# A change to a kernel

A Trainium2 kernel in Tile. Each change is traced through the code before it is run; then its result is given, and at the end why.

## The inputs

From the reference program:

~~~python
D_MODEL = 1024
BATCH = 1
SEQ = 128
DEPTH = 2
DEC_BATCH = 1
DEC_SEQ = 1024
PAST_LEN = 128
GRID_W = 64
N_ATT = (DEPTH + 1) // 2
N_CONV = DEPTH // 2
H_DIFF = 4
DH_DIFF = 64
DIFF_QK = H_DIFF * 2 * DH_DIFF
DIFF_V = H_DIFF * 2 * DH_DIFF
H_MLA = 8
Q_LORA = 256
KV_LORA = 128
QK_NOPE = 64
QK_ROPE = 32
V_MLA = 64
ATT_IN = 2 * DIFF_QK + DIFF_V + Q_LORA + KV_LORA + QK_ROPE
ATT_SPLITS = [DIFF_QK, 2 * DIFF_QK, 2 * DIFF_QK + DIFF_V, 2 * DIFF_QK + DIFF_V + Q_LORA,
              2 * DIFF_QK + DIFF_V + Q_LORA + KV_LORA]
ATT_OUT = DIFF_V + H_MLA * V_MLA
CONV_CH = 512
CONV_WIDTH = 31
POOL_CH = 512
POOL_WINDOWS = (2, 4, 8, 16)
POOL_GROUPS = len(POOL_WINDOWS)
POOL_GC = POOL_CH // POOL_GROUPS
CONV_IN = 2 * CONV_CH + POOL_CH
CONV_OUT = CONV_CH + POOL_CH
D_FF = 4 * D_MODEL
ROPE_BASE = 10000.0
Q_BLOCK = 128
NORM_EPS = 1e-5
DEEPNORM_ALPHA = (2 * DEPTH) ** 0.25
DEEPNORM_BETA = (8 * DEPTH) ** -0.25
kernel_name = 'hybrid_diffattn_mla_conformer_pool_dit'
~~~

The reference program's inputs, by name, type and shape:

~~~text
x_prompt: float32 [1, 128, 1024]
x_sample: float32 [1, 1024, 1024]
cache_diff_k: float32 [1, 1, 128, 4, 128]
cache_diff_v: float32 [1, 1, 128, 4, 128]
cache_mla_ckv: float32 [1, 1, 128, 128]
cache_mla_krope: float32 [1, 1, 128, 32]
c: float32 [1, 1024]
c_ctx: float32 [1024]
w_ada: float32 [2, 1024, 6144]
b_ada: float32 [2, 6144]
ln_mix_g: float32 [2, 1024]
ln_mix_b: float32 [2, 1024]
ln_mlp_g: float32 [2, 1024]
ln_mlp_b: float32 [2, 1024]
w_mlp_in: float32 [2, 1024, 4096]
w_mlp_out: float32 [2, 4096, 1024]
w_att_in: float32 [1, 1024, 1952]
w_uq: float32 [1, 256, 768]
w_ukv: float32 [1, 128, 1024]
q_norm_g: float32 [1, 256]
kv_norm_g: float32 [1, 128]
lam_q1: float32 [1, 64]
lam_k1: float32 [1, 64]
lam_q2: float32 [1, 64]
lam_k2: float32 [1, 64]
diff_norm_g: float32 [1, 128]
w_att_out: float32 [1, 1024, 1024]
w_conv_in: float32 [1, 1024, 1536]
conv_w: float32 [1, 31, 512]
conv_b: float32 [1, 512]
conv_norm_g: float32 [1, 512]
conv_norm_b: float32 [1, 512]
w_pool: float32 [1, 4, 128, 128]
pool_scale: float32 [1, 512]
w_conv_out: float32 [1, 1024, 1024]
~~~

## The kernel

This version passes the check below. Parts that the changes do not touch are left out, as marked.

~~~python
import math
from contextlib import ExitStack, contextmanager
import numpy as np
import concourse.bass as bass
import concourse.tile as tile
from concourse import mybir
from concourse.masks import make_identity
from concourse._compat import with_exitstack
F32 = mybir.dt.float32
F32R = mybir.dt.float32r
AF = mybir.ActivationFunctionType
ALU = mybir.AluOpType
# ... lines 13 to 28 left out
CW = 31
PADL = 15
POOLW = (2, 4, 8, 16)
def rope_table():
# ... lines 33 to 38 left out
    for half in (16, 8):
        r, c = ang(row, half).astype(np.float64), ang(col, half).astype(np.float64)
        outs.append(np.concatenate([np.cos(r), np.cos(r), np.cos(c), np.cos(c)], 1))
        outs.append(np.concatenate([-np.sin(r), np.sin(r), -np.sin(c), np.sin(c)], 1))
    return np.concatenate(outs, 1).astype(np.float32)
def pool_table():
    out = np.zeros((4, 4, 8), np.float32)
    for g, w in enumerate(POOLW):
        for e, (n, t0) in enumerate(((SEQ_S, 0), (SEQ_S, SEQ_S - 8), (P, 0), (P, P - 8))):
            t = np.arange(t0, t0 + 8)
            lo = np.maximum(t - w // 2, 0)
# ... lines 50 to 56 stand in the diff
    PE, ACT, DVE, POOL, SP = nc.tensor, nc.scalar, nc.vector, nc.gpsimd, nc.sync
    ST = {"a": ACT, "p": POOL, "s": SP}[CFG["st"]]
    LD = {"a": ACT, "p": POOL, "s": SP}[CFG["ld"]]
    dbg = dbg or {}
    def hi(eng, out, src):
        if eng == "a":
            ACT.copy(out, src)
        elif eng == "p":
            POOL.tensor_scalar(out, src, 1.0, 0.0, op0=ALU.mult, op1=ALU.add)
        else:
            DVE.tensor_copy(out, src)
    def lo(eng, out, src, h):
# ... lines 69 to 76 left out
    class Pipe:
        def __init__(self):
            self.gens = []
        def add(self, g, skip=0):
            if next(g, self) is not self:
                self.gens.append([g, skip])
        def step(self):
            left = []
            for it in self.gens:
# ... lines 86 to 89 left out
                left.append(it)
# ... lines 91 to 94 left out
    def run_all(g):
        for _ in g:
            pass
    class Order:
# ... lines 99 to 101 left out
        def __init__(self, bufs, rings={}):
# ... lines 103 to 110 left out
        def has(self, op):
            for b in op["take"]:
                if b in self.free:
                    if self.free[b] < op["take"].count(b):
                        return False
                else:
                    _, r, ids, _ = self.slots(b)
# ... lines 118 to 120 left out
        def take(self, op):
            for b in op["take"]:
# ... lines 123 to 135 left out
        def add(self, eng, ns, fn, deps=(), take=(), give=(), prio=None):
            op = dict(eng=eng, ns=ns, fn=fn, need=[d for d in deps if d is not None], take=take, give=give,
                      prio=(len(self.ops) if prio is None else prio, len(self.ops)), end=None)
            self.ops.append(op)
            return op
        def ready(self, op):
# ... lines 142 to 144 left out
        def emit(self, spare=None):
            todo = {}
            for op in sorted(self.ops, key=lambda p: p["prio"]):
                todo.setdefault(op["eng"], []).append(op)
            until = {e: 0 for e in todo}
            now, done, left = 0, [], len(self.ops)
            while left:
# ... lines 152 to 156 left out
                for e, ops in todo.items():
                    if until[e] > now:
                        later.append(until[e])
                        continue
                    for op in ops[: self.AHEAD]:
                        at = self.ready(op)
                        if at is None:
                            continue
                        if at > now:
                            later.append(at)
                            continue
                        if any(b in short for b in op["take"]) or not self.has(op):
                            short.update(op["take"])
# ... lines 170 to 177 left out
                    self.take(op)
                    op["end"] = until[e] = now + op["ns"]
                    done.append(op)
                    later.append(op["end"])
                    op["fn"]()
                if spare:
                    later.append(now + 100)
# ... lines 185 to 193 left out
    big = ctx.enter_context(tc.tile_pool(name="big", bufs=6))
    rawp = ctx.enter_context(tc.tile_pool(name="rawp", bufs=2))
    def raw_tile(name):
        return rawp.tile([P, 1024], F32, tag="raw", name=name)
    def phase(es, side):
        def mk(nm, b, **k):
            if "space" not in k:
                k["side"] = side
            return es.enter_context(tc.tile_pool(name=nm, bufs=b, reuse_waits="tile", **k))
        return mk
    wcount = [0]
    def load_w(src, pool, mid=None, engs=("a", "v"), name="w", keep=None, kept=None):
        n = wcount[0]
        wcount[0] += 1
        raw = raw_tile(f"raw{n}")
# ... lines 209 to 211 left out
        hi(engs[0], w[:, 0], raw)
        if kept is not None:
            SP.dma_start(out=w[:, 1].bitcast(F32), in_=kept)
        else:
            lo(engs[1], w[:, 1], raw, w[:, 0])
# ... lines 217 to 281 left out
        DVE.tensor_tensor(out=lpr, in0=lq[:, 0::2, :], in1=lq[:, 1::2, :], op=ALU.mult)
        ls = sp.tile([P, 2], F32, name="ls")
        DVE.tensor_reduce(out=ls, in_=lpr, axis=AX.X, op=ALU.add)
        le = sp.tile([P, 2], F32, name="le")
        ACT.activation(le, ls, AF.Exp)
        DVE.tensor_tensor(out=lam, in0=le[:, 0:1], in1=le[:, 1:2], op=ALU.subtract)
        DVE.tensor_scalar(lam, lam, float(LAM_INIT), None, op0=ALU.add)
# ... lines 289 to 292 left out
    def ada(l, s, h, sp, psm, pst, engs, raws=None, rb=3, ab_=1, between=None):
        c0 = s * D + h * 512
        def raw_half(name):
            return raws.tile([P, 1024], F32, tag="raw", bufs=rb, name=name) if raws else raw_tile(name)
# ... lines 297 to 302 left out
        for k2 in range(4):
# ... lines 304 to 308 left out
            for _ in range(CFG["bt"]) if between else ():
# ... lines 310 to 332 left out
        for c in range(2) if off_pe else ():
            parts = raw_half(f"ap{l}{s}{h}{c}").rearrange("p (i n) -> p i n", i=2).bitcast(F32R)
            hi("a", parts[:, 0], acc[:, c])
            lo(CFG["qe"][2], parts[:, 1], acc[:, c], parts[:, 0])
            for i in range(2):
                PE.matmul(ps[:2, :], pick[:, c, :], parts[:, i], start=c == 0 and i == 0 and not on_pe, stop=c == 1 and i == 1)
        am = sp.tile([P, 512], F32, tag="am", bufs=ab_, name=f"am{l}{s}{h}")[:2]
        hi(CFG["qe"][3], am, ps[:2, :])
# ... lines 341 to 348 left out
        DVE.tensor_tensor(out=mt[:, :, 4 * h : 4 * h + 4], in0=pt[:, :8].rearrange("p (k c) -> p c k", k=4), in1=b, op=ALU.add)
# ... lines 350 to 355 left out
    ab = {}
    def make_ab(key, l, s_sh, s_sc, ln):
        A = const.tile([P, 2, KD], F32, name=f"A{key}")
        B = const.tile([P, 2, KD], F32, name=f"B{key}")
        DVE.tensor_scalar(A, mods[l, s_sc], 1.0, None, op0=ALU.add)
# ... lines 361 to 368 left out
        ab[key] = (A, B)
    def make_xm(key, n, src, tmp, pst, engs=("p", "v"), xb=3):
        A, B = ab[key]
        xh = big.tile([P, KD, 384], F32R, tag="big", name=f"xh_{key}{n}")
        xl = big.tile([P, KD, 384], F32R, tag="big", name=f"xl_{key}{n}")
        segs = [(0, 384, 0)] if n < 2 else [(0, 256, 0), (256, 384, 1)]
        for k in range(KD):
# ... lines 376 to 378 left out
            t = tmp.tile([P, 384], F32, tag="xt", bufs=xb, name=f"xm_{key}{n}{k}")
            for s0, s1, c in segs:
                ACT.activation(t[:, s0:s1], ps[:, s0:s1], AF.Identity, scale=A[:, c, k : k + 1], bias=B[:, c, k : k + 1])
            hi(engs[0], xh[:, k, :], t)
            lo(engs[1], xl[:, k, :], t, xh[:, k, :])
# ... lines 384 to 388 left out
        st = sp.tile([P, 2, 6], F32, tag="bst", name=f"bst{i}")
# ... lines 390 to 431 left out
        DVE.tensor_tensor(out=t1, in0=src, in1=cos, op=ALU.mult)
# ... lines 433 to 439 left out
    def load_section(wpl, c0, n, raws=None, engs=("a", "v")):
        out = []
        for k2 in range(4):
            i = wcount[0]
            wcount[0] += 1
            raw = raws.tile([P, 1024], F32, tag="raw", bufs=8, name=f"raw{i}") if raws else raw_tile(f"raw{i}")
            rv = raw.rearrange("p (m n) -> p m n", m=2)[:, :, :n]
            SP.dma_start(out=rv, in_=a["w_att_in"][0][k2 * 256 : (k2 + 1) * 256, c0 : c0 + n].rearrange("(m p) n -> p m n", p=P))
            for m in range(2):
                w = wpl.tile([P, 2, 512], F32R, tag="w", name=f"wa{i}{m}")
                hi(engs[0], w[:, 0, :n], rv[:, m])
                lo(engs[1], w[:, 1, :n], rv[:, m], w[:, 0, :n])
                out.append(w)
        return out
    def att_in_phase(x, es, wpl, ws):
        with es:
# ... lines 456 to 460 left out
            late = phase(first, "left")("ai_late", 1)
# ... lines 462 to 471 left out
            wuq = late.tile([P, 2, 2, 768], F32R, name="wuq")
            for k in range(2):
                raw = tmp.tile([P, 1024], F32, tag="qs", name=f"rawuq{k}")
                SP.dma_start(out=raw[:, :768], in_=a["w_uq"][0, k * P : (k + 1) * P, :])
                hi("a", wuq[:, 0, k, :], raw[:, :768])
                lo("v", wuq[:, 1, k, :], raw[:, :768], wuq[:, 0, k, :])
            wkv = late.tile([P, 2, 2, 512], F32R, name="wkv")
# ... lines 479 to 491 left out
            def mla_v(t, slot):
                c0 = {**{i: i * P for i in range(NS)}, "ctx": SEQ_S, "prompt": TOK}[slot]
                ps = psu.tile([P, 512], F32, tag="mm", name=f"mv{slot}")
                mm3(ps, [ckvT[:, i, c0 : c0 + P] for i in range(2)], [wkv[:, i, 1, :] for i in range(2)], True, True)
                if slot == "prompt":
                    vmp = tmp.tile([P, 512], F32, tag="stg", bufs=CFG["stg"], name="vmp")
# ... lines 498 to 511 left out
            ck = tmp.tile([P, 512], F32, tag="stg", bufs=CFG["stg"], name="ck")
            SP.dma_start(out=ck, in_=a["cache_diff_k"][0, 0].rearrange("t h d -> t (h d)"))
            cv = tmp.tile([P, 512], F32, tag="stg", bufs=CFG["stg"], name="cv")
# ... lines 515 to 521 left out
            kc = tmp.tile([P, 512], F32, tag="stg", bufs=CFG["stg"], name="kc")
# ... lines 523 to 537 left out
            kpp = late.tile([P, P], F32, name="kpp")
            def project(ws, t, n, name):
                ps = (psu if name == "sec_q" and t % 2 else psm).tile([P, 512], F32, tag="mm", name=f"{name}{t}")
# ... lines 541 to 543 left out
            def sec_a(t, ps):
# ... lines 545 to 590 left out
                for hf in range(2):
                    pq = psu.tile([P, 512], F32, tag="mm", name=f"uq{t}{hf}")
                    for k in range(2):
                        mm3(pq[:, :384], [cq[:, i, k * P : (k + 1) * P] for i in range(2)],
                            [wuq[:, i, k, hf * 384 : (hf + 1) * 384] for i in range(2)], k == 0, k == 1)
                    ACT.activation(qs[:, hf * 4 : hf * 4 + 4, 0:96], pq[:, :384].rearrange("p (h e) -> p h e", h=4), AF.Copy, scale=-(96 ** -0.5))
# ... lines 597 to 602 left out
                for hf in range(2):
                    pq = pst.tile([P, 512], F32, tag="t", name=f"qmt{t}{hf}")
# ... lines 605 to 612 left out
                        st = tmp.tile([P, 512], F32, tag="stg", bufs=CFG["stg"], name=f"qmp{hf}")
# ... lines 614 to 634 left out
                    so = tmp.tile([P, 4, P], F32, tag="stg", bufs=CFG["stg"], name=f"{nm}o{t}{g}")
# ... lines 636 to 651 left out
                    kp = tmp.tile([P, 512], F32, tag="stg", bufs=CFG["stg"], name="kprm")
# ... lines 653 to 660 left out
                so = tmp.tile([P, 512], F32, tag="stg", bufs=CFG["stg"], name=f"pro{slot}")
                DVE.tensor_copy(so, pt)
                ST.dma_start(out=pd_d[:, slot, :], in_=so)
            def sec_v(t, ps):
# ... lines 665 to 668 left out
                else:
                    vp = tmp.tile([P, 512], F32, tag="stg", bufs=CFG["stg"], name="vprm")
# ... lines 671 to 674 left out
            def sec_q(t, ps):
                qv = qx.tile([P, 512], F32, tag="qraw", name=f"qraw{t}")
                ACT.activation(qv, ps, AF.Copy, scale=-0.125)
                if t < NS:
                    rq = tmp.tile([P, 8, 64], F32, tag="rop", name=f"rq{t}")
# ... lines 680 to 696 left out
                    ps = psu.tile([P, 512], F32, tag="mm", name=f"mk{pair}{n}")
# ... lines 698 to 702 left out
                ps = psu.tile([P, 512], F32, tag="mm", name=f"mkp{pair}")
# ... lines 704 to 712 left out
            qx = pool("ai_qx", CFG["qx"])
# ... lines 714 to 723 left out
    def attention_phase():
        ot = [[big.tile([P, KD, 384], F32R, tag="big", name=f"o{part}{n}") for part in range(2)] for n in range(3)]
        with ExitStack() as es:
# ... lines 727 to 730 left out
            vp = pool("at_v", 2)
# ... lines 732 to 736 left out
            def o_parts(k, rows, tok0, n, eh, el, f32src):
                done = 0
                while done < n:
                    c, off = divmod(tok0 + done, 384)
                    m = min(n - done, 384 - off)
                    oh, ol = ot[c][0][rows, k, off : off + m], ot[c][1][rows, k, off : off + m]
# ... lines 743 to 837 left out
            class PromptDiff(Prompt):
# ... lines 839 to 849 left out
                def plan(self, od, pr, after):
# ... lines 851 to 854 left out
                    def out():
                        self.ou = ep.tile([P, TOK], F32, tag="e", name="pdou")[:, :512]
                        DVE.tensor_copy(self.ou, self.po)
                    def parts(f):
                        for h in range(HD):
                            o_parts(h, slice(0, P), SEQ_S, P, "a" if f else None, None if f else "v", self.ou[:, h * P : (h + 1) * P])
# ... lines 861 to 882 left out
                        def out(g=g):
                            self.f = sp.tile([P, 2, P], F32, tag="pmv", bufs=1, name=f"pmv{g}")
                            for j in range(2):
                                ACT.copy(self.f[64 * j : 64 * j + 64], self.po[:64].rearrange("p (a j n) -> p j a n", a=2, j=2)[:, j])
# ... lines 887 to 891 left out
            class Unit:
# ... lines 893 to 904 left out
                def plan_tr(self, od, pr, ready, av_ns):
# ... lines 906 to 916 left out
                    if self.j:
                        for g in range(3):
                            a = od.add("pe", av_ns[g], lambda g=g: self.av(g), self.pair.ends if g == 0 else [a],
                                       take=("t",) if g == 0 else (), give=("pt", "pt"), prio=pr + pri["AV"] + g)
# ... lines 921 to 942 left out
            class DiffUnit(Unit):
# ... lines 944 to 950 left out
                def plan(self, od, n):
# ... lines 952 to 960 left out
                    if self.j:
                        o = od.add("a", 330, self.out, [self.last_av], give=("t",), prio=pr + self.pri["O"])
                        self.pair.head.outs.append(o)
                        if self.pr == 3:
                            hd = self.pair.head
                            w = DiffNorm(lambda: hd.ou, SEQ_S, self.h, lambda: hd.sums).plan(od, hd.outs, pr + self.pri["N"])
                            od.add("p", 4600, lambda: o_put(self.h, slice(0, P), 0, None, SEQ_S, ("p", "p"), hd.ou), [w], prio=pr + self.pri["N"] + 205)
# ... lines 968 to 998 left out
                def out(self):
                    pr, hd = self.pr, self.pair.head
                    ACT.copy(hd.ou[:, pr * 256 : (pr + 1) * 256], self.pair.po[:, :256])
            class MlaUnit(Unit):
                pri = CFG["mpri"]
                lo_pool = CFG["mlp"]
# ... lines 1005 to 1008 left out
                def plan(self, od, n):
                    pr = 100 * n
                    sc = []
                    for c in range(3):
                        sc.append(od.add("pe", 519, lambda c=c: self.score(c), sc[-1:], take=("s",) if c == 0 else (), prio=pr + self.pri["S"] + c))
                    self.scored = sc[-1]
                    mx = od.add("v", 1350, self.maxes, sc, prio=pr + self.pri["MX"])
                    ex = od.add("a", 1420, self.exps, [mx], take=("e",), give=("s",), prio=pr + self.pri["EX"])
                    self.plan_tr(od, pr, ex, (710, 710, 710))
                    if self.j:
                        hd = self.pair.head
                        o = od.add("a", 370, self.out0, [self.last_av], prio=pr + self.pri["O"])
                        hd.outs.append(od.add("v", 430, self.out1, [o], give=("t",), prio=pr + self.pri["O"] + 1))
                        if self.pr == 3:
                            hd.norm_plan(od, pr + self.pri["N"])
# ... lines 1024 to 1050 left out
            class Head:
# ... lines 1052 to 1067 left out
                def norm_plan(self, od, pr):
                    w = od.add("v", 170, self.recips, self.outs, prio=pr)
                    w = od.add("v", 1300, self.diag, [w], take=("e",), prio=pr + 1)
                    for c in range(2):
                        b = od.add("pe", 870, lambda c=c: self.spread(c), [w], take=("t",), give=("e",) if c else (), prio=pr + 2 + c)
# ... lines 1073 to 1078 left out
            def load_head(i):
                hd = heads[i]
                hd.sums = sp.tile([P, 8], F32, tag="sums", bufs=3, name=f"sums{i}")
                if i < HD:
# ... lines 1083 to 1090 left out
                    hd.v = vp.tile([P, NK, 2, P], F32R, tag="v", name=f"v{h}")
                    SP.dma_start(out=hd.v.bitcast(F32), in_=vd_d[:, h])
                    hd.ou = raw_tile(f"ou{h}")
                else:
# ... lines 1095 to 1102 left out
                    if h % 2 == 0:
                        vt[0] = vp.tile([P, 2, NK, 2, 64], F32R, tag="v", name=f"vm{h}")
# ... lines 1105 to 1108 left out
            for i in range(HD + HM):
                for pr in range(4):
# ... lines 1111 to 1113 left out
                    pairs.append(p)
# ... lines 1115 to 1136 left out
            for prompt, n in zip((PromptDiff(), PromptMla()), CFG["pn"]):
# ... lines 1138 to 1140 left out
            with tc.manual_schedule(engines={mybir.EngineType.PE, mybir.EngineType.Activation, mybir.EngineType.DVE, mybir.EngineType.Pool}):
                od.emit()
        return ot
    def out_phase(l, ot, w_name, x_first, key, before=None):
        with ExitStack() as es:
# ... lines 1146 to 1151 left out
            def load(wpl, k):
                w[k] = load_w(a[w_name][0, k * P : (k + 1) * P, :], wpl, engs=("a", CFG["wo"][ks.index(k)]), name="wo")
            def product(t):
                pp = psm if l == 0 or t % 3 < 2 else psx
                pss = [pp.tile([P, 512], F32, tag="mm", name=f"op{l}{t}{h}") for h in range(2)]
# ... lines 1157 to 1161 left out
            if l == 0:
# ... lines 1163 to 1168 left out
                for i, k in enumerate(ks):
                    load(wp if i < 4 else wpl, k)
# ... lines 1171 to 1189 left out
            def tail(t, pss):
# ... lines 1191 to 1203 left out
                norm_tile(r, sp, f"o{l}{t}", on_act=CFG["op_act"])
                ST.dma_start(out=xres_d[t], in_=r)
                rs[t] = r
                if t % 3 == 2:
                    yield
                    x.append(make_xm(key, t // 3, rs, tmp, pst, engs=CFG["op_xm"], xb=CFG["oxb"]))
            for t in range(NT):
                pss = first[t] if t in first else product(t)
                if l == 0 and t in CFG["oa"]:
                    pipe.add(ada(0, 5, CFG["oa"].index(t), adp, (psa, "t"), (psa, "t"), CFG["ae"][3], adp), CFG["al"])
# ... lines 1214 to 1217 left out
    def mlp_phase(l, x, key, uy=None, cvs=None):
        last = l == 1
        NCH = FF // 256
        LAG = CFG["lag"] if uy else NCH
        with ExitStack() as es:
# ... lines 1223 to 1226 left out
            hp = pool("ml_h", 1)
# ... lines 1228 to 1238 left out
            for i in range(4):
                hp.tile([P, 2, 2, 384], F32R, tag=f"h{3 - i if l else i}", name=f"h{l}_{i}")
            turn = [0]
            def next_pool():
                turn[0] += 1
                return wl if turn[0] % 3 == 1 else wp
# ... lines 1245 to 1256 left out
            def m1(c, n, w):
                ht = hp.tile([P, 2, 2, 384], F32R, tag=f"h{hcount[0] % 4}", name=f"h{l}{c}{n}")
                hcount[0] += 1
                for m in range(2):
                    ps = ps1.tile([P, 512], F32, tag="mm", name=f"m1{l}{c}{n}{m}")
                    for k in range(KD):
                        wt = w[k // 4]
                        cols = slice((k % 4) * 256 + m * P, (k % 4) * 256 + (m + 1) * P)
                        mm3(ps[:, :384], [wt[:, i, cols] for i in range(2)], [x[n][i][:, k, :] for i in range(2)], k == 0, k == KD - 1)
# ... lines 1266 to 1271 left out
            RQ = CFG["rq"][l]
            def m2(c, t, hw, gs=None, quarters=None):
# ... lines 1274 to 1276 left out
                for h in range(2):
                    hs = slice(h * 512, (h + 1) * 512)
                    ps = ps2.tile([P, 512], F32, tag="mm", name=f"m2{l}{c}{t}{h}")
# ... lines 1280 to 1292 left out
            for n in range(3):
                with prio(CFG["m1_prio"][n]):
# ... lines 1295 to 1319 left out
            def finish(t, lt):
                dst = (o["y_sample"][0, t * P : (t + 1) * P, :] if t < NS else o["y_prompt"][0]) if last else xres_d[t]
                if last and t in CFG["fin_v"]:
# ... lines 1323 to 1330 left out
                if last:
                    (POOL if t < CFG["fin_pool"] else DVE).tensor_tensor(out=y[t], in0=y[t], in1=lt[:, 0, :], op=ALU.mult)
                    POOL.tensor_tensor(out=y[t], in0=y[t], in1=lt[:, 1, :], op=ALU.add)
                ST.dma_start(out=dst, in_=y[t])
            adas = [(*ls, h) for ls in (((1, 5),) if last else ((1, 0), (1, 1), (1, 2), (1, 3), (1, 4))) for h in range(2)]
# ... lines 1336 to 1344 left out
            for c in range(NCH - 1):
                if adas:
                    pipe.add(ada(*adas.pop(0), adp, (pst, "t"), (pst, "t"), CFG["ae"][2]))
                elif c == RQ and not last:
# ... lines 1349 to 1360 left out
                if end:
                    w2n = load2(c + 1)
                    if last:
                        tl = big.tile([P, 3, D], F32, tag="big", name="tail")
# ... lines 1365 to 1370 left out
                for n in range(3 if c < LAG else 2):
# ... lines 1372 to 1376 left out
                    if end:
                        hw.append((hts.pop((c + 1, n)), w2n))
                    if end and n == 2:
                        prompt_residual(xr8)
                    for t in CFG["eo"] if end and n == 2 else range(3 * n, 3 * n + 3):
# ... lines 1382 to 1386 left out
                    if end:
# ... lines 1388 to 1391 left out
                        if gp is None and not uy:
                            gp = hp.tile([P, 1536], F32, tag=f"h{3 * (c + 1) % 4}", name="gp")[:, :D]
                            load_bc(gp, gate_d[l, 5][1])
                        if not last:
                            x_next.append(make_xm(key, n, y, tmp, pst, engs=CFG["xm_engs"] if n < 2 else CFG["xm_last"]))
# ... lines 1397 to 1401 left out
            for c in range(LAG, NCH, 2):
# ... lines 1403 to 1406 left out
                for _ in range(CFG["ci"][(c - LAG) // 2]):
# ... lines 1408 to 1420 left out
                if end:
                    gp = hp.tile([P, 1536], F32, tag=f"h{hcount[0] % 4}", name="gp")[:, :D]
                    load_bc(gp, gate_d[l, 5][1])
                    prompt_residual(load_xr8())
                for t in CFG["eo"] if end else range(6, NT):
# ... lines 1426 to 1428 left out
            x_next.append(make_xm(key, 2, y, tmp, pst, engs=CFG["xm_last"]))
# ... lines 1430 to 1437 left out
    def conv_begin(cvs, i, x, w, psp, tmp, uy):
# ... lines 1439 to 1442 left out
        for n in range(2):
            pss = []
            for e in range(2):
                ps = psp.tile([P, 512], F32, tag="mm", name=f"ci{i}{n}{e}")
                for k in range(KD):
                    mm3(ps[:, :384], [w[e][:, h, k * P : (k + 1) * P] for h in range(2)], [x[n][h][:, k, :] for h in range(2)], k == 0, k == KD - 1)
                pss.append(ps)
                if e == 0:
                    sg = tmp.tile([P, 384], F32, tag="xt", bufs=3, name=f"csg{i}{n}")
                    ACT.activation(sg, ps[:, :384], AF.Sigmoid)
            for c0, m, d0 in pieces(n, PADL):
                DVE.tensor_tensor(out=u[:, d0 : d0 + m], in0=pss[1][:, c0 : c0 + m], in1=sg[:, c0 : c0 + m], op=ALU.mult)
        with prio(CFG["tapp"]):
            for j in range(CFG["tt"][i]):
# ... lines 1457 to 1464 left out
    def conv_phase(x, cvs, uyes):
# ... lines 1466 to 1472 left out
        if CFG["cvo"]:
            cp = pool("cv_c", 2)
        if not CFG["cvo"]:
# ... lines 1476 to 1485 left out
        Order.CHAIN = CFG["chain"]
        od = Order({}, {"raw": 2, "w": 4, "mm": 4, "sg": 3, "tap": 3, "cn": 3, "k": 2, "wdg": 2, "l": 2})
        def load(src, mid, lo_eng, pri, name):
            box = {}
            def dma():
                box["raw"] = raw = raw_tile(f"raw{name}")
                SP.dma_start(out=raw.rearrange("p (m n) -> p m n", m=mid), in_=src)
                box["w"] = wp.tile([P, 2, 1024], F32R, tag="w", name=name)
            w = d = box["op"] = od.add("sp", 2500, dma, take=("raw", "w"), prio=pri)
            w = od.add("a", 1050, lambda: hi("a", box["w"][:, 0], box["raw"]), [w], prio=pri)
            w = od.add(lo_eng, 1130 if lo_eng == "v" else 2300, lambda: lo(lo_eng, box["w"][:, 1], box["raw"], box["w"][:, 0]), [w], give=(("raw", d),), prio=pri)
            return box, w
        def proj(box, n, nm, ready, pri, give=()):
            def fn():
                box[nm, n] = ps = psm.tile([P, 512], F32, tag="mm", name=f"cv{nm}{n}")
                w = box["w"]
                for k in range(KD):
                    mm3(ps[:, :384], [w[:, i, k * P : (k + 1) * P] for i in range(2)], [x[n][i][:, k, :] for i in range(2)], k == 0, k == KD - 1)
            return od.add("pe", 3850, fn, ready + late[n], take=("mm",), give=give, prio=pri)
        late = [[], [], [od.add("x", CFG["late"], lambda: None)]]
        dgs, zs, gated, wrs, win, done, tabs = {}, {}, {}, {}, {}, {}, {}
        last = [None] * 3
        def conv_in(i, pri):
            (bg, rg), (ba, ra) = [load(W[:, c * P : (c + 1) * P].rearrange("(k p) n -> p k n", p=P), KD, CFG["clo"][2 * i + e], pri, f"wc{c}")
                                  for e, c in enumerate((4 + i, i))]
            for n in (2,):
                g = proj(bg, n, f"g{i}", [rg, ra], pri, (("w", bg["op"]),) if n == 2 else ())
                q = proj(ba, n, f"a{i}", [rg, ra], pri, (("w", ba["op"]),) if n == 2 else ())
                box = {}
                def sig(n=n, box=box):
                    box["sg"] = sp.tile([P, 384], F32, tag="sg", bufs=3, name=f"sg{i}{n}")
                    ACT.activation(box["sg"], bg[f"g{i}", n][:, :384], AF.Sigmoid)
                def mul(n=n, box=box):
                    for c0, m, d0 in pieces(n, PADL):
                        DVE.tensor_tensor(out=cvs["u", i][:, d0 : d0 + m], in0=ba[f"a{i}", n][:, c0 : c0 + m], in1=box["sg"][:, c0 : c0 + m], op=ALU.mult)
                s = od.add("a", 500, sig, [g], take=("sg",), give=(("mm", g),), prio=pri)
                gated[i, n] = od.add("v", 480, mul, [s, q], give=(("mm", q), ("sg", s)), prio=pri)
        never = dict(end=None, eng=None)
        class Taps:
            def __init__(self, i, c0, c1, at, npe):
                self.i, self.c0, self.c1, self.m = i, c0, c1, c1 - c0
                self.need = gated.get((i, min((c1 + PADL - 1) // 384, 2)))
                self.at, self.npe, self.v, self.ends = at or npe, npe, None, []
                self.first = od.add("y", 1, lambda: None, [never])
                self.through = od.add("y", 1, lambda: None, [never])
                for n, (b0, b1) in enumerate(CH):
                    if c0 < b1 and b0 < c1:
                        done.setdefault((i, n), []).append(self.through)
            def step(self, now, last):
# ... lines 1535 to 1537 left out
                op = dict(eng="v", ns=225 + self.m * 103 // 100, need=[need] if need else [], take=(), give=(), prio=None, end=None)
                at = od.ready(op)
                if at is None or at > now and not (last and self.v):
# ... lines 1541 to 1544 left out
                op["fn"] = lambda: conv_tap(cvs, self.i, j, self.c0, self.c1, not self.npe)
# ... lines 1546 to 1552 left out
        def pe_taps(i):
            npe = CFG["npe"][i]
            for n, (c0, c1) in enumerate(PCH[i] if npe else ()):
                box = {}
                def fn(c0=c0, c1=c1, box=box, n=n):
                    box["ps"] = psk.tile([P, 512], F32, tag="k", name=f"tp{i}{n}")[:, : c1 - c0]
                    for j in range(npe):
                        PE.matmul(box["ps"], dgs[i][:, j, :], cvs["u", i][:, j + c0 : j + c1], start=j == 0, stop=j == npe - 1)
                p = od.add("pe", npe * (c1 - c0) * 168 // 100, fn, [gated[i, min((c1 + PADL - 1) // 384, 2)], diags[i]], take=("k",),
                           give=(("wdg", diags[i]),) if n == len(PCH[i]) - 1 else (), prio=CFG["ppri"][i])
                over = [u for u in units if u.i == i and u.c0 < c1 and c0 < u.c1]
                def merge(c0=c0, c1=c1, box=box):
                    acc = cvs["acc", i][:, c0:c1]
                    DVE.scalar_tensor_tensor(out=acc, in0=box["ps"], scalar=vec("conv_b", i), in1=acc, op0=ALU.add, op1=ALU.add)
                m = od.add("v", 225 + (c1 - c0) * 103 // 100, merge, [p] + [u.first for u in over], give=(("k", p),), prio=-1)
                for u in over:
                    u.ends.append(m)
        units, diags = [], {}
        def diag(i):
            npe = CFG["npe"][i]
            def fn():
                dgs[i] = sp.tile([P, max(CFG["npe"]), P], F32, tag="wdg", bufs=2, name=f"wdg{i}")
                for j in range(npe):
                    ACT.activation(dgs[i][:, j, :], ident, AF.Copy, scale=convw[:, i, j : j + 1])
            if npe:
                diags[i] = od.add("a", 280 * npe, fn, take=("wdg",), prio=500 + i)
        def spare(e, now):
            if e == "v":
                live = [u for u in units if u.at < CW][: CFG["live"]]
                for force in (False, True):
                    for u in live:
# ... lines 1584 to 1586 left out
        def pool_in(gs, pri):
            zin = {g: [] for g in gs}
            ws = {g: load(W[:, (8 + g) * P : (9 + g) * P].rearrange("(k p) n -> p k n", p=P), KD, CFG["clo"][8 + g], pri, f"wz{g}") for g in gs}
            st = {}
            for g in gs:
                def start(g=g):
                    z = zs[g] = zp.tile([P, ZL], F32, tag="z", name=f"z{g}")
                    for c0, c1 in ((0, HB), (ZP, ZP + HB), (ZL - HB, ZL)):
                        POOL.memset(z[:, c0:c1], 0.0)
                st[g] = od.add("p", 150, start, [ws[g][1]], prio=pri)
            for n in range(3):
                for g in gs:
                    box, r = ws[g]
                    last[n] = q = proj(box, n, f"z{g}", [r], pri, (("w", box["op"]),) if n == 2 else ())
                    def out(g=g, n=n, box=box):
                        for c0, m, d0 in pieces(n, HB):
                            ACT.copy(zs[g][:, d0 : d0 + m], box[f"z{g}", n][:, c0 : c0 + m])
                    zin[g].append(od.add("a", 500, out, [q, st[g]], give=(("mm", q),), prio=pri))
            for g in gs:
                windows(g, zin[g], pri + CFG["wpri"])
        def windows(g, ready, pri):
            w, box = POOLW[g], {}
            e = CFG["we"][g]
            steps = w.bit_length() - 1
            def adds():
                s, ln = zs[g], ZL
# ... lines 1613 to 1617 left out
                box["s"] = s
            t = win[g, "adds"] = od.add(e, (2620 if e == "p" else 1300) * steps, adds, ready, take=(("tap", steps),), prio=pri)
            b0 = HB - w // 2
            def mean():
                s, z = box["s"], zs[g]
                for e, c0 in enumerate((0, SEQ_S - HB, SEQ_S + HB, ZN - HB)):
                    k = b0 + c0
                    DVE.tensor_tensor(out=s[:, k : k + HB], in0=s[:, k : k + HB], in1=tabs["pcnt"][:, g, e], op=ALU.mult)
                DVE.scalar_tensor_tensor(out=z[:, HB : HB + ZN], in0=s[:, b0 : b0 + ZN], scalar=1.0 / w, in1=z[:, HB : HB + ZN],
                                         op0=ALU.mult, op1=ALU.subtract)
            win[g] = od.add("v", 1700, mean, [t, tabs["op"]], give=(("tap", t),), prio=pri)
        oc = {}
        def parts(n):
            if n not in oc:
                oc[n] = [big.tile([P, KD, 384], F32R, tag="big", name=f"oc{part}{n}") for part in range(2)]
            return oc[n]
        def pool_out(g, n, pri):
            box = {}
            sc = vec("pool_scale", g)
            def fn():
                m = 384 if n < 2 else ZN - 768
                box["ps"] = psl.tile([P, 512], F32, tag="t", name=f"wp{g}{n}")
                PE.matmul(box["ps"][:, :m], wrs[g], zs[g][:, HB + n * 384 : HB + n * 384 + m], start=True, stop=True)
            def out(part):
                for c0, d0, q in [(0, 0, 384)] if n < 2 else [(0, 0, 256), (256 + HB, 256, 128)]:
                    oh, ol = [t[:, 4 + g, d0 : d0 + q] for t in parts(n)]
                    ps = box["ps"][:, c0 : c0 + q]
                    if part == 0:
                        ACT.activation(oh, ps, AF.Copy, scale=sc)
                    else:
                        DVE.scalar_tensor_tensor(out=ol, in0=ps, scalar=sc, in1=oh.bitcast(F32), op0=ALU.mult, op1=ALU.subtract)
            t = od.add("pe", 700, fn, [win[g], tabs["op"]], take=("l",), prio=pri)
            w = od.add("a", 500, lambda: out(0), [t, last[n]], prio=pri)
            od.add("v", 530, lambda: out(1), [w], give=(("l", t),), prio=pri)
        def norm(n, pri):
            xn, ready = {}, []
            need = [op for i in range(4) for op in done.get((i, n), ())] + [done.get(n - 1)]
            for j in range(3):
                t = 3 * n + j
                b = {}
                def tr(t=t, b=b):
                    c0 = t * P if t < NS else SEQ_S + PADL
                    b["ps"] = ps = psk.tile([P, 512], F32, tag="k", name=f"ct{t}")
                    for i in range(4):
                        PE.transpose(ps[:, i * P : (i + 1) * P], cvs["acc", i][:, c0 : c0 + P], ident)
# ... lines 1663 to 1673 left out
                def out(t=t, j=j, b=b):
                    xn[j] = cp.tile([P, 512], F32, tag="cn", bufs=3, name=f"cn{t}")
                    ACT.activation(xn[j], b["ps"], AF.Identity, scale=b["rs"][:, :1], bias=b["rs"][:, 1:2])
                p = od.add("pe", 450, tr, need, take=("k",), prio=pri)
                w = od.add("v", 760, stats, [p], prio=pri)
                w = od.add("p", 470, root, [w], prio=pri)
                w = od.add("v", 80, shift, [w], prio=pri)
                ready.append(od.add("a", 670, out, [w], take=("cn",), give=(("k", p),), prio=pri))
            for i in range(4):
                b = {}
                def back(i=i, b=b):
                    b["ps"] = ps = psl.tile([P, 512], F32, tag="t", name=f"cb{n}{i}")
                    for j in range(3):
                        PE.transpose(ps[:, j * P : (j + 1) * P], xn[j][:, i * P : (i + 1) * P], ident)
                def silu(i=i, b=b):
                    b["t"] = sp.tile([P, 384], F32, tag="sg", bufs=3, name=f"cs{n}{i}")
                    ACT.activation(b["t"], b["ps"][:, :384], AF.Silu, scale=vec("conv_norm_g", i), bias=vec("conv_norm_b", i))
                p = done[n] = od.add("pe", 340, back, ready, take=("l",), give=[("cn", r) for r in ready] if i == 3 else (), prio=pri)
                s = od.add("a", 560, silu, [p, last[n]], take=("sg",), give=(("l", p),), prio=pri)
                oh = CFG["ohi"]
                w = od.add(oh, 560, lambda i=i, b=b: hi(oh, parts(n)[0][:, i, :], b["t"]), [s, last[n]], prio=pri)
                od.add("v", 470, lambda i=i, b=b: lo("v", parts(n)[1][:, i, :], b["t"], parts(n)[0][:, i, :]), [w], give=(("sg", s),), prio=pri)
        def small():
            tabs["pcnt"] = sp.tile([P, 4, 4, HB], F32, tag="pcnt", bufs=1, name="pcnt")
            load_bc(tabs["pcnt"], a["pcnt"])
            for g in range(4):
                wrs[g] = sp.tile([P, P], F32, tag="wpr", bufs=4, name=f"wpr{g}")
                SP.dma_start(out=wrs[g], in_=a["w_pool"][0, g])
        tabs["op"] = od.add("sp", 2000, small, prio=250)
        for n, w in enumerate(CFG["cord"]):
            if isinstance(w, int):
                conv_in(w, 100 * n)
                diag(w)
            else:
                pool_in([int(c) for c in w], 100 * n)
        units += [Taps(i, 0, UA, CFG["tt"][i], 0) for i in range(4) if CFG["tt"][i] < CW] + [Taps(i, UA, UN, 0, CFG["npe"][i]) for i in CFG["tseq"]]
        for i in range(4):
            pe_taps(i)
        for n in range(3):
            norm(n, CFG["npri"])
            for g in (int(c) for w in CFG["cord"] if isinstance(w, str) for c in w):
                pool_out(g, n, CFG["npri"])
        wo = {}
        for k in (4, 5, 6, 7):
            box, _ = load(a["w_conv_out"][0, k * P : (k + 1) * P, :], 1, CFG["wolo"], CFG["wopri"], f"wo1{k}")
            wo[k] = box
        with tc.manual_schedule(engines={getattr(mybir.EngineType, e) for e in CFG["cman"]}):
# ... lines 1721 to 1725 left out
        return [oc[n] for n in range(3)], ({k: b["w"] for k, b in wo.items()}, psl, outer, close)
    es_in = ExitStack()
    wpl = phase(es_in, "left")("ai_w", CFG["wp"])
    with ExitStack() as es:
        pool = phase(es, "right")
        xp = pool("s0x", CFG["xb"])
# ... lines 1732 to 1734 left out
        with tc.manual_schedule(engines={mybir.EngineType.SP}):
            with ExitStack() as es2:
# ... lines 1737 to 1742 left out
                for s_ in range(2):
                    for h_ in range(2):
                        run_all(ada(0, s_, h_, ap_, (psm, "mm"), (pst, "t"), CFG["ae"][0], raws, 8, between=small))
                run_all(small)
                make_ab("a0", 0, 0, 1, None)
# ... lines 1748 to 1753 left out
                x[2] = make_xm("a0", 2, xs, tmp, pst, xb=2)
                ws = load_section(wpl, 1536, 416, raws, CFG["sa"])
                load_x(0)
            x[0] = make_xm("a0", 0, xs, tmp, pst, xb=2)
            load_x(1)
            x[1] = make_xm("a0", 1, xs, tmp, pst, xb=2)
    att_in_phase(x, es_in, wpl, ws)
    ot = attention_phase()
    wp = ctx.enter_context(tc.tile_pool(name="wp", bufs=4, side="right", reuse_waits="tile"))
# ... lines 1763 to 1766 left out
    oc, before = conv_phase(x, cvs, uyes)
    with ExitStack() as es:
        if CFG["spo"]:
            es.enter_context(tc.manual_schedule(engines={mybir.EngineType.SP}))
        x = out_phase(1, oc, "w_conv_out", False, "f1", before)
# ... lines 1772 to 1778 left out
def kernel(**inputs):
# ... lines 1780 to 1798 left out
    return tuple(r.results[0][f"out_{n}"] for n, _ in _OUTS)
~~~

## The check

Each version is built for the chip and then run in the instruction-level simulator with its race detector on. The run must end, and the outputs must be finite and agree with the reference within bounds. A version can fail by a data race, a semaphore race, a deadlock, NaN or inf, wrong values, a read of memory that it has not written, or a refusal by the build. The simulator fills memory that was never written with NaN and refuses most reads of bytes that still belong to an earlier tile. Tile gives a tile its slot at its first write; tiles of one tag take their slots in the order in which the code first writes them, while other ready work may be reordered; a deadlock over slots is found when the kernel is built.

## Change 1, to the kernel above

~~~diff
--- before.py
+++ after.py
@@ -50,7 +50,7 @@
             hi = np.minimum(t + w // 2 - 1, n - 1)
             out[g, e] = w / (hi - lo + 1).astype(np.float32)
     return out
-CFG = {'fin_v': (6, 7), 'eo': (8, 6, 7), 'xm_last': ('p', 'v'), 'cvo': 0, 'spo': 0, 'wt': 0, 'wopri': 2000, 'wolo': 'v', 'mk': (2, 3, 4, 5), 'al': 1, 'ab': 2, 'hp': (0, 2, 5, 7, 10, 12), 'oa': (2, 5), 'bt': 2, 'xb': 6, 'qe': 'aapa', 'wp': 10, 'sa': ('p', 'v'), 'ae': ('vvvvtttttttttttt', 'v', 'vp', 'va'), 'pn': (46, 62), 'dpri': {'AV': 279, 'TF': -71, 'T': 79, 'CB': 324, 'O': -91, 'RC': 21, 'EX': 285, 'MX': 29, 'LO': 71, 'HI': 12, 'S': -214, 'N': -247, 'NO': 34}, 'dlp': (0, 1, 2), 'mpri': {'AV': 298, 'TF': -153, 'T': -2, 'CB': 63, 'O': 155, 'RC': -35, 'EX': 194, 'MX': 108, 'LO': 298, 'HI': -84, 'S': -403, 'N': 48, 'NO': -214}, 'mlp': (), 'qx': 2, 'a0': 1, 'stg': 3, 'wa': 4, 'st': 'a', 'ld': 's', 'sp_prio': 0, 'm1_prio': (0, 0, 0), 'rq': (10, 10), 'wo': 'vvvvvvvv', 'op_act': True, 'op_xm': ('a', 'v'), 'fin_pool': 9, 'xm_engs': ('p', 'v'), 'lo': 'ppp', 'nd': (21, 21, 20, 16), 'npe': (8, 8, 8, 8), 'cord': ('32', 0, 1, 2, 3, '10'), 'tpri': 1000, 'npri': 0, 'wpri': 0, 'cpri': 0, 'we': 'pppp', 'oxb': 2, 'tseq': (0, 1, 2, 3), 'lag': 6, 'ci': (2, 1, 1, 0, 0), 'tt': (31, 31, 31, 31), 'tapp': 40, 'live': 4, 'pq': 2, 'sth': 6, 'chain': 60, 'ohi': 'a', 'ppri': (110, 210, 310, 410), 'late': 25000, 'clo': 'vvvvvvvvvvvv', 'cman': ('Activation', 'DVE', 'Pool'), 'tch': (((0, 369), (369, 1167)), ((0, 1167),), ((0, 1167),), ((0, 384), (384, 768), (768, 1167)))}
+CFG = {'fin_v': (6, 7), 'eo': (8, 6, 7), 'xm_last': ('p', 'v'), 'cvo': 0, 'spo': 0, 'wt': 0, 'wopri': 2000, 'wolo': 'v', 'mk': (2, 3, 4, 5), 'al': 1, 'ab': 2, 'hp': (0, 2, 5, 7, 10, 12), 'oa': (2, 5), 'bt': 2, 'xb': 6, 'qe': 'aapa', 'wp': 10, 'sa': ('p', 'v'), 'ae': ('vvvvtttttttttttt', 'v', 'vp', 'va'), 'pn': (46, 62), 'dpri': {'AV': 279, 'TF': -71, 'T': 79, 'CB': 324, 'O': -91, 'RC': 21, 'EX': 285, 'MX': 29, 'LO': 71, 'HI': 12, 'S': -214, 'N': -247, 'NO': 34}, 'dlp': (0, 1, 2), 'mpri': {'AV': 298, 'TF': -153, 'T': -2, 'CB': 63, 'O': 155, 'RC': -35, 'EX': 194, 'MX': 108, 'LO': 298, 'HI': -84, 'S': -403, 'N': 48, 'NO': -214}, 'mlp': (), 'qx': 2, 'a0': 1, 'stg': 3, 'wa': 4, 'st': 'a', 'ld': 's', 'sp_prio': 0, 'm1_prio': (0, 0, 0), 'rq': (10, 10), 'wo': 'vvvvvvvv', 'op_act': True, 'op_xm': ('a', 'v'), 'fin_pool': 9, 'xm_engs': ('p', 'v'), 'lo': 'ppp', 'nd': (21, 21, 20, 16), 'npe': (8, 8, 8, 8), 'cord': ('32', '10', 0, 1, 2, 3), 'tpri': 1000, 'npri': 0, 'wpri': 0, 'cpri': 0, 'we': 'pppp', 'oxb': 2, 'tseq': (0, 1, 2, 3), 'lag': 6, 'ci': (2, 1, 1, 0, 0), 'tt': (31, 31, 31, 31), 'tapp': 40, 'live': 4, 'pq': 2, 'sth': 6, 'chain': 60, 'ohi': 'a', 'ppri': (110, 210, 310, 410), 'late': 25000, 'clo': 'vvvvvvvvvvvv', 'cman': ('Activation', 'DVE', 'Pool'), 'tch': (((0, 369), (369, 1167)), ((0, 1167),), ((0, 1167),), ((0, 384), (384, 768), (768, 1167)))}
 @with_exitstack
 def trunk(ctx: ExitStack, tc: tile.TileContext, a: dict, o: dict, dbg=None):
     nc = tc.nc
~~~

### Trace

1. The diff has one hunk, on the `CFG` line. Only `cord` changes, from `('32', 0, 1, 2, 3, '10')` to `('32', '10', 0, 1, 2, 3)`. It drives `conv_in`, `diag` and `pool_in` in `conv_phase`, and the g order of `pool_out`. Affected are op priorities, the `last[n]` entries, ring users `raw`, `w`, `mm`, `tap`, `l`, and the first writes of the `oc` tiles, tag `big`. No shape or byte total changes.

2. Priorities from `for n, w in enumerate(CFG["cord"])`: pool groups 3 and 2 at 0, groups 1 and 0 now at 100 (were 500), conv 0..3 at 200, 300, 400, 500 (were 100..400). Does `pool_out` still cover each group? The string filter yields 3, 2, 1, 0 as before, and `win[g]` exists for all four. `gated` and `diags` are filled before `Taps` and `pe_taps` are built. Names close.

3. Tap priorities `ppri` (110, 210, 310, 410) now precede their conv chunks. `pe_taps` lists `gated[...]` and `diags[i]` as deps, so a tap is not emitted before u is written. That only changes what waits.

4. What does `last[n]` protect? It is set only in `pool_in`: `last[n] = q = proj(box, n, f"z{g}", ...)`. Before, the final value was group 0's projection at priority 500, behind every conv projection. Now it is group 0's projection at priority 100. `conv_in` reads chunk 2 too: `for n in (2,):` calls `proj(bg, n, ...)` and `proj(ba, n, ...)`, which multiply by `x[n][i][:, k, :]`. Those eight projections now sit at 200..500, after `last[2]`.

5. Who depends on that? `parts(n)` creates `oc[n]` from `big`, whose pool has `bufs=6`. The input x holds six big tiles (xh and xl for three chunks), and `oc` needs six more. So the final `oc` pair must take slots of x[2], whichever order is used for the first two. The first write is ACT's `ACT.activation(oh, ps, AF.Copy, scale=sc)` in `pool_out`, with deps `[t, last[n]]`, at `npri` 0. For n=2 the only guard for x[2]'s readers was `last[2]`.

6. Do the conv projections nevertheless get emitted first? Run the model clock. PE projections cost 3850 ns. The twelve pool projections take about 46 us. Chunk 2 starts only after `late` = 25000. Groups 3 and 2 finish chunk 2 near 33 us. Window adds for group 3 take 2620*4 = 10480 ns, then `mean` 1700 ns, giving `win[3]` near 45 us. Group 0's chunk 2 projection ends near 46 to 50 us. Then `pool_out(3, 2)` needs one of two `l` slots, 700 ns of PE and an ACT op of 500 ns, all at priority 0, so it goes before anything at 200 or more. It is emitted near 50 us.

7. Where are the conv weights then? Ring `w` has 4 slots, all used by the four pool groups until their chunk 2 projections. Conv needs eight loads and eight projections, 8*3850 = 31 us of PE after the pool ones, so conv 3 ends near 80 us. With four w slots, the loads for conv 2 and 3 cannot be taken until conv 0's and conv 1's projections give slots back, near 54 us and later. Their `hi("a", box["w"][:, 0], box["raw"])` is an ACT op, emitted after the oc[2] write.

8. Does Tile order this away? `Activation` is in `cman`, so its order is the emitted one. The oc[2] write waits for release of an x[2] tile, which depends on all its accessors, conv 2 and 3 projections included. Those wait for weights cast by ACT instructions behind the blocked write. Reordering PE does not help, since ACT is fixed. That is a cycle: ACT write → slot release → PE projection → ACT cast.

9. Could the estimates flip this? The margin is about 30 us, and the slot ring keeps the last casts late. The `AHEAD` and `CHAIN` rules are not fully printed; the window must already span the priority 0 ops, which fits. The `norm` path also uses `last[n]` but for chunk 2 waits for taps of all four conv groups, which need `gated`, so it is safe there; only `pool_out` breaks.

10. Might it be stale data instead? The slot goes over only after all readers finish, so no overwrite of x[2] occurs; the wait is never met. Weighing these, the cycle is found when slots are assigned at build, before any simulation. Forecast: a deadlock over the `big` slots.

Verdict before the run: it deadlocks (chance of passing: 5 in 100).

### Result

The version deadlocked.

~~~text
DeadlockException: Deadlock detected!
Tile oc02_18701 (needed by I-18703, InstActivation from kernel.py::1646) is waiting for a slot of tag 'big' of pool 'big' (bufs=6); all of that tag's slots are held by oc00_18557, oc01_18649, oc10_18558, oc11_18650, xh_a12_18082, xl_a12_18083.
Tile rawwc2_18790 (needed by I-18791, InstDMACopy from kernel.py::1492) is waiting for a slot of tag 'raw' of pool 'rawp' (bufs=2); all of that tag's slots are held by rawwc1_18696, rawwc6_18745.
If the tiles on a line above must be live at the same time, raise bufs= for their tag or give some of them another tag.
  line 1796, in kernel: with _tile.TileContext(nc, schedule_with_timeline_sim=True) as tc:
~~~

## Trying a fix

Steps 4, 5 and 8 hold: oc02_18701 is chunk 2's first pool_out write, guarded only by last[2]; xh_a12 and xl_a12 await the conv projections. The second line's rawwc1_18696 and rawwc6_18745 hold both raw slots, so wc2 stalls. last[2] must name conv_in's final projection.

~~~diff
--- before.py
+++ after.py
@@ -1511,5 +1511,5 @@
             for n in (2,):
                 g = proj(bg, n, f"g{i}", [rg, ra], pri, (("w", bg["op"]),) if n == 2 else ())
-                q = proj(ba, n, f"a{i}", [rg, ra], pri, (("w", ba["op"]),) if n == 2 else ())
+                last[n] = q = proj(ba, n, f"a{i}", [rg, ra], pri, (("w", ba["op"]),) if n == 2 else ())
                 box = {}
                 def sig(n=n, box=box):
~~~

With cord unchanged, last[2] becomes conv 3's second projection at 500. Its weights reuse w slots that the pool groups have already returned, so its readers and casts precede the oc02 write. Two pool_out products may hold both l slots meanwhile, but conv projections take mm and never l, so no cycle appears. What remains is the reordered taps and windows, and the unprinted parts of emit, which could hide another ring fault. Chance of passing: 86 in 100.

The patched version passed the check.

The run confirms that the later `last[2]` removes the deadlock; the patched version was not run on a chip. The patch cures the fault and keeps `cord`. Three wordings need correction. "Its weights reuse w slots that the pool groups have already returned" does not fit conv 3: the pool groups' four slots go to the weights of conv 0 and 1, and the loads for conv 2 and 3 wait for slots that earlier conv projections give back, as step 7 says. "guarded only by last[2]" leaves out `t` in `[t, last[n]]`. "must name" is too strong, since depending on all the readers would serve. Naming one projection does not by itself cover a reader emitted after it; that the other readers come first rests on the priorities and on lines of `emit` that are left out.

## Why change 1 failed

A new tile takes a slot only when the readers of the tile in it are done, and an engine in `cman` runs in the emitted order, so the taking write has to be emitted behind every instruction of its engine that those readers wait for, here among them the ACT casts of the conv weights. The rule comes from the code and the message. Before the change, group 0's projection at priority 500 put `last[2]` behind the conv projections; the change moved it to 100, ahead of them.

On a chip. The build stops while the instructions are being ordered, so no program exists and nothing reaches a chip.

The trace in hindsight. The forecast was right, by the real cause, and steps 4 and 5 decided it. Step 5's "the only guard" is exact except for the group's own projections: through `win[g]`, `t` also waits for those. Steps 7 and 8 are incomplete: "Those wait for weights cast by ACT instructions", said of "conv 2 and 3", leaves out conv 1, whose second weight is `wc1`; its raw tile was still held. Step 6's sums hold (12 × 3850 = 46200 ns, 4 × 2620 = 10480 ns), but its emission time near 50 us is an estimate. Step 9 left a doubt over the left-out `AHEAD` and `CHAIN` rules. The result settles it: the write of `oc02` did come before the last readers of `x[2]` were done, and the patched version, which changes only `last[n]`, passed.

To carry over. When a change reorders a planned list, check each variable that stands for "the last reader" of a tile: if only some readers set it, a write that takes over the tile's slot can be ordered ahead of the others on a manually scheduled engine, and it deadlocks if they wait for a later instruction of that engine.
